# A change to a kernel

A Trainium2 kernel in raw Bass. Each change is traced through the code before it is run; then its result is given, and at the end why.

## The inputs

From the reference program:

~~~python
D_MODEL = 1024
BATCH = 1
SEQ = 256
DEPTH = 2
N_EVEN = (DEPTH + 1) // 2
N_ODD = DEPTH // 2
CONV_WIDTH = 4
NORM_EPS = 1e-6
LRU_WIDTH = D_MODEL
LRU_BLOCKS = 16
LRU_BLOCK = LRU_WIDTH // LRU_BLOCKS
LRU_C = 8.0
SSD_WIDTH = D_MODEL
SSD_HEAD_DIM = 64
SSD_HEADS = SSD_WIDTH // SSD_HEAD_DIM
SSD_GROUPS = 2
SSD_STATE = 128
SSD_CHUNK = 128
SSD_CONV_CH = SSD_WIDTH + 2 * SSD_GROUPS * SSD_STATE
REC_IN = 2 * LRU_WIDTH + SSD_WIDTH + SSD_CONV_CH + SSD_HEADS
REC_OUT = LRU_WIDTH + SSD_WIDTH
ATT_HEADS = 16
ATT_HEAD_DIM = D_MODEL // ATT_HEADS
ATT_WIDTH = ATT_HEADS * ATT_HEAD_DIM
ROPE_DIM = ATT_HEAD_DIM // 4
ROPE_THETA = 500000.0
DILATED_PATTERNS = ((128, 1), (512, 4), (2048, 16))
FFN_HIDDEN = -(-8 * D_MODEL // (3 * 256)) * 256
CHUNK = 64
Q_BLOCK = 128
MLA_HEADS = 8
MLA_Q_LORA = 512
MLA_KV_LORA = 256
MLA_NOPE = 128
MLA_ROPE = 64
MLA_V = 128
MLA_WIDTH = MLA_HEADS * MLA_V
ROPE_BASE = 10000.0
RWKV_HEAD = 64
RWKV_HEADS = D_MODEL // RWKV_HEAD
GLA_HEADS = 4
def setup_inputs(seed=0):
    out = dict(first_inputs(seed))
    for name, value in second_inputs(seed + 1).items():
        if name != "x":
            out[name + "_2"] = value
    return out
def setup_inputs(seed=0):
    import zlib
    import numpy as np
    out = dict(_drawn_inputs(seed))
    spreads = {}
    factors = {'lru_b_r': 8.0,
     'lru_b_i': 8.0,
     'att_norm': 3.026,
     'att_q_norm': 5.515,
     'att_k_norm': 5.918,
     'norm_post_2': 3.047,
     'rwkv_k_a_2': 4.559,
     'rwkv_r_k_2': 4.173}
    for name, (base, spread) in spreads.items():
        noise = np.random.default_rng([zlib.crc32(name.encode()), seed]).standard_normal(out[name].shape)
        drawn = base * np.exp(spread * noise) if base else spread * noise
        out[name] = jnp.asarray(drawn.astype(out[name].dtype))
    for name, factor in factors.items():
        out[name] = (out[name] * factor).astype(out[name].dtype)
    return out
~~~

## The kernel

This version passes the check below. Parts that the changes do not touch are left out, as marked.

~~~python
from contextlib import ExitStack
import numpy as np
import concourse.bass as bass
from concourse import mybir
F32 = mybir.dt.float32
F32R = mybir.dt.float32r
I32 = mybir.dt.int32
ALU = mybir.AluOpType
ACT = mybir.ActivationFunctionType
AX = mybir.AxisListType.X
P = 128
T = 256
TT = T // P
D = 1024
DK = D // P
# ... lines 16 to 19 left out
CH = 64
# ... lines 21 to 26 left out
    same = s // CH == t // CH
# ... lines 28 to 75 left out
    at, n = {}, 0
    for name, a in parts.items():
        at[name] = (n, n + a.shape[1])
# ... lines 79 to 90 left out
    at, pack, row = {}, 0, 0
# ... lines 92 to 94 left out
        at[name] = (pack, row, n)
# ... lines 96 to 108 left out
        self.sem, self.counts = sem, {}
    def due(self, eng, n=1):
        k = self.counts[id(eng)] = self.counts.get(id(eng), 0) + n
        return k
# ... lines 113 to 116 left out
        tile, full, free = self.banks[self.filled % len(self.banks)]
        self.filled += 1
        return tile, free, full.sem
    def empty(self):
        self.emptied += 1
        return self.banks[(self.emptied - 1) % len(self.banks)]
def program(nc, A, out, stop=None):
    with ExitStack() as ctx:
        def sem(name):
            return Count(ctx.enter_context(nc.semaphore(name)))
        def flat(x):
            return x.rearrange("p a b -> p (a b)")
# ... lines 129 to 139 left out
        def buf(*shape):
            n = int(np.prod(shape))
            at = place[0]
            place[0] += n
            assert place[0] <= AR, ("the arena is too small", place[0])
            v = common[:, at:at + n] if at < COMMON else arena[:, at - COMMON:at - COMMON + n]
            if len(shape) == 2:
                v = v.rearrange("p (a b) -> p a b", a=shape[0])
            if len(shape) == 3:
                v = v.rearrange("p (a b c) -> p a b c", a=shape[0], b=shape[1])
            return v
# ... lines 151 to 184 left out
        def col(name, i=0, n=1):
            name, _, l = name.partition("/")
            pack, row, rows = VEC_AT[name]
            at = pack * P + row + i + (int(l) * (rows // 2) if l else 0)
            return cols[:, at:at + n]
        X = buf(DK, T)
        H = buf(DK, T)
        STAT = buf(4, T)
        biases = buf(4)
# ... lines 194 to 248 left out
        MX, SM = [buf(TT) for _ in range(2)], [buf(TT) for _ in range(4)]
# ... lines 250 to 273 left out
        QN, KN, ZM, OM, SQM = (buf(DK, T) for _ in range(5))
# ... lines 275 to 277 left out
        MSC, MPR, MPT = ([buf(CAUSAL) for _ in range(n)] for n in (2, 3, 2))
        MMX, MSM = [buf(TT) for _ in range(2)], [buf(TT) for _ in range(3)]
# ... lines 280 to 284 left out
        GQ, GK, GE, GX, GY, GC, GD, KINV, KTE = (buf(4, T) for _ in range(9))
# ... lines 286 to 290 left out
        KTT = [[buf(4, P) for _ in range(2)], [flat(GY)[:, c * 512:c * 512 + 512].rearrange("p (a b) -> p a b", a=4) for c in range(2)]]
        AT = [buf(4, P), flat(GC)[:, 0:512].rearrange("p (a b) -> p a b", a=4)]
        GS = [None] + [buf(4, T) for _ in range(3)]
# ... lines 294 to 296 left out
        raw = [buf(DK, T + 1) for _ in range(3)]
        R_LOW = rounded(DK, T, at=aligned() + DK * T)
        KQ, KR_, V_ = buf(2, DK, T), buf(DK, T), buf(DK, T)
        KKDD, R = KQ[:, 0], KQ[:, 1]
# ... lines 301 to 306 left out
        INV_UB = [buf(2, 16, CH) for _ in range(TT)]
        KV_UV = [buf(2, 16, CH), flat(raw[0])[:, 0:2 * 16 * CH].rearrange("p (x h c) -> p x h c", x=2, h=16)]
        ST = [buf(DK, CH) for _ in range(2 * TT)]
        at_products = place[0]
        ZT, WT, BVT = buf(16, CH), buf(DK, P), buf(16, CH)
# ... lines 312 to 316 left out
        KAI = buf(8)
        assert place[0] <= AR
# ... lines 319 to 325 stand in the diff
        BDT, KDT, VTK, KKT = ([buf(D), None] for _ in range(4))
        after_tokens = place[0]
        AN[0], TURNED[0], GN[0] = (buf(16, CH) for _ in range(3))
        assert place[0] <= lent + HIGHS * UNIT + 2 * DK * T
        place[0] = after_tokens
        VTK[1], KKT[1], KDT[1] = (buf(D) for _ in range(3))
        BDT[1] = AN[1].rearrange("p h c -> p (h c)")
        KKD, BDF, BONUS = (x[:, :, 0:T] for x in raw)
        KFACTOR = flat(W2).rearrange("p (a b) -> p a b", a=DK)
        RK = KFACTOR
        UT = BVT
        IU, BQ = ([x.rearrange("p x (k e) c -> p k e x c", e=2) for x in pair] for pair in (INV_UB, KV_UV))
        ZR = BDF
# ... lines 339 to 349 left out
        vector_step, scalar_step = sem("vector_step_done"), sem("scalar_step_done")
        vbanks = Banks(psum[2:5], [sem(f"full_for_vector_{i}") for i in range(3)],
                       [sem(f"vector_emptied_{i}") for i in range(3)])
        abanks = Banks(psum[5:8], [sem(f"full_for_scalar_{i}") for i in range(3)],
                       [sem(f"scalar_emptied_{i}") for i in range(3)])
# ... lines 355 to 357 left out
        first_high, first_split = sem("stage_input_high"), sem("stage_input_split")
        direct_normed, direct_high, direct_split = sem("direct_normed"), sem("direct_high"), sem("direct_split")
# ... lines 360 to 366 stand in the diff
        bv_ready = sem("bv_ready")
        condition_ready = sem("condition_ready")
        conv_fronts_zeroed = sem("conv_fronts_zeroed")
        cumulated = sem("cumulated")
        decay_in = sem("decay_in")
        decay_out = sem("decay_out")
# ... lines 373 to 380 stand in the diff
        gla_sums = sem("gla_sums")
        head_normed = sem("head_normed")
        head_rms = sem("head_rms")
        head_squares = sem("head_squares")
# ... lines 385 to 388 left out
        inner_summed = sem("inner_summed")
# ... lines 390 to 399 left out
        lora_zeroed = sem("lora_zeroed")
# ... lines 401 to 408 stand in the diff
        merged = sem("merged")
# ... lines 410 to 418 left out
        rate_ready = sem("rate_ready")
# ... lines 420 to 428 stand in the diff
        ssd_operand = sem("ssd_operand")
# ... lines 430 to 452 left out
        def along(c, a, b):
            return c.unsqueeze(2).to_broadcast([P, a, b])
        def over(c, a, b):
            return c.unsqueeze(1).to_broadcast([P, a, b])
# ... lines 457 to 602 left out
        def take_units(eng, job, step, before=None, only=None):
            for i in range(job.n) if only is None else only:
                if before:
                    before(i)
                s = (job.at + i) % 2
                eng.wait_ge(unit_used.sem, job.done(i))
                step(i, psum[s].rearrange("p (a b) -> p a b", a=2), taken[s].sem, (job.at + i) // 2)
# ... lines 610 to 619 left out
        def two(dst, i, lo=0, n=T):
# ... lines 621 to 627 left out
        def keep(dst, func, lo=0):
            return lambda i, bank, done, rounds: act.activation(two(dst, i, lo), bank, func).then_inc(done, 1)
# ... lines 630 to 679 left out
        def gained_high_act(k, gain):
            act.activation(H_PARTS[0][:, k, :], X[:, k, :], ACT.Copy, scale=gain(k))\
# ... lines 682 to 687 left out
        def square_pair_act(i):
            act.activation(two(H, i), two(X, i), ACT.Square)\
# ... lines 690 to 702 left out
        def ffn_gain(l):
            return lambda k: col("ffn_norm", 8 * l + k)
        att_gain = lambda k: col("att_norm", k)
        def shift_act(l):
            for k in range(DK):
                act.wait_ge(scaled.sem, scaled.due(act))
                act.activation(HX[0][:, k, :], H[:, k, :], ACT.Identity, bias=MODS[l][:, k:k + 1])\
                   .then_inc(layer_high.sem, 1)
        def layer_raw_act(l):
            act.wait_ge(layer_split.sem, (DK + 1) * l + DK)
            for k in range(DK):
                act.activation(H[:, k, :], H[:, k, :], ACT.Identity, bias=MODS[l][:, k:k + 1])\
                   .then_inc(layer_raw.sem, 1)
        def head_sums_pe(sq, nt, banks, wait=True):
            if wait:
                pe.wait_ge(head_squares.sem, head_squares.due(pe))
            for k in range(0, nt, 2):
                bank, free, done = banks.fill()
                pe.wait_ge(free.sem, free.due(pe))
                pe.matmul(bank, ones64, flat(sq[:, k:k + 2, :]), start=True, stop=True).then_inc(done, 1)
        def turn_pe(pieces, banks):
            for i in range(0, len(pieces), 4):
                bank, free, done = banks.fill()
                pe.wait_ge(free.sem, free.due(pe))
                for n, x in enumerate(pieces[i:i + 4]):
                    last = pe.transpose(bank[:, n * P:n * P + P], x, ident)
# ... lines 729 to 739 stand in the diff
            dve.reciprocal(b, b)\
               .then_inc(vector_step.sem, 1)
# ... lines 742 to 760 left out
            dve.wait_ge(vector_step.sem, vector_step.due(dve))
            dve.scalar_tensor_tensor(dst, c, 2.0, b, ALU.mult, ALU.add)\
# ... lines 763 to 772 stand in the diff
            return lambda i, slot: [(slot[:, :, 0:c], v[:, k:k + DK, lo + i * P:lo + i * P + c])]
        def token_columns(w, lo):
            v = w.rearrange("(k p) n -> p k n", p=P)
            return lambda i, slot: [(slot, v[:, i % 2 * 4:i % 2 * 4 + 4, lo + i // 2 * COLS:lo + i // 2 * COLS + COLS])]
# ... lines 777 to 788 left out
        def ffn_loads(l):
            up = A["ffn_w_gate_up"][l].rearrange("(k p) n -> p k n", p=P)
            def loads(i, slot):
                lo = 0 if slot is WHOLE_UP[0] else FFN - COLS // 2
                return [(slot[:, 0:DK, :], up[:, :, bass.ds(i * (COLS // 2) + lo, COLS)])]
# ... lines 794 to 800 left out
        def second_jobs(l):
# ... lines 802 to 805 left out
            def columns(w, lo, c=P):
                v = w.rearrange("(k p) n -> p k n", p=P)
                return lambda i, slot: [(slot[:, :, 0:c], v[:, :, lo + i * P:lo + i * P + c])]
# ... lines 809 to 812 left out
            def kr_loads(i, slot):
                frm = wv[:, :, IN_AT["kr"]:IN_AT["kr"] + 64]
                return [(slot[:, :, 0:64], frm), (slot[:, :, 64:128], frm)]
            def gv_loads(i, slot):
                lo = IN_AT["gv"] + i // 2 * COLS
                return [(slot, wv[:, i % 2 * 4:i % 2 * 4 + 4, lo:lo + COLS])]
            def head_loads(v, kt, heads, lo, c):
                return lambda i, slot: [(slot[:, k, :].rearrange("p (h c) -> p h c", h=heads),
# ... lines 821 to 844 left out
        at = 0
# ... lines 846 to 849 left out
        at, job_of = 0, []
# ... lines 851 to 920 left out
        def attend_act(heads, sc, pr, pt, mx, sm, meanwhile):
            for i in range(heads + 4):
# ... lines 923 to 929 left out
                if i < heads:
                    act.wait_ge(scores_ready.sem, scores_ready.due(act))
                    n = i % 2
                    for t in range(TT):
                        sig = probs_ready if t else scalar_step
                        act.activation(pr[i % 3][:, ROWS[t]], sc[n][:, ROWS[t]], ACT.Exp, bias=mx[n][:, t:t + 1],
                            scale=-1.0, accum_out=sm[i % 3][:, t:t + 1])\
# ... lines 937 to 940 left out
        def pair_scores_of_heads_pe(p):
            pair = [vbanks.fill() for _ in range(2)]
            for _, free, _ in pair:
                pe.wait_ge(free.sem, free.due(pe))
            for t in range(TT):
                for e in range(2):
                    bank, _, done = pair[e]
# ... lines 948 to 1023 left out
        def attend_pairs_act():
            def exponentials(h):
                act.wait_ge(scores_ready.sem, scores_ready.due(act))
                for t in range(TT):
                    sig = probs_ready if t else scalar_step
                    act.activation(PR[h % 4][:, ROWS[t]], SC[h % 2][:, ROWS[t]], ACT.Exp, bias=MX[h % 2][:, t:t + 1],
                        scale=-1.0, accum_out=SM[h % 4][:, t:t + 1])\
# ... lines 1031 to 1327 left out
        def fill_both(banks):
            pair = [banks.fill() for _ in range(2)]
# ... lines 1330 to 1332 left out
        feat = [slice(e * CH, e * CH + CH) for e in range(2)]
# ... lines 1334 to 1372 left out
        def inverse_update_pe(t, half):
# ... lines 1374 to 1376 left out
            for n in range(4):
                k = half * 4 + n
                for c in range(2):
                    for e in range(2):
                        last = pe.matmul(bank[e][feat[c], n * CH:n * CH + CH], TURNED[t][feat[e], 2 * k + c, :], GN[t][feat[e], c * DK + k, :], start=True, stop=True)
                        if (n, c) == (3, 1):
                            last.then_inc(done[e], 1)
        def before_values_pe(t):
# ... lines 1385 to 1387 left out
            for e in range(2):
                for k in range(DK):
                    h = 2 * k + e
                    for c in range(2):
                        last = pe.matmul(bank[e][feat[c], k * CH:k * CH + CH], BQ[t][feat[c], k, e, 0, :],
                                         VTK[t][feat[c], h * CH:h * CH + CH], start=True, stop=True)
                last.then_inc(done[e], 1)
        def inverse_keys_pe(t):
            bank, done = fill_both(vbanks)
            for k in range(DK):
                for e in range(2):
                    h = 2 * k + e
                    for c in range(2):
                        last = pe.matmul(bank[c][feat[e], k * CH:k * CH + CH], KKT[t][feat[c], h * CH:h * CH + CH],
                                         IU[t][feat[c], k, e, 0, :], start=True, stop=True)
                        if (k, e) == (DK - 1, 1):
                            last.then_inc(done[c], 1)
        def inverse_values_pe(t):
            pe.wait_ge(bv_ready.sem, bv_ready.due(pe))
            bank, done = fill_both(vbanks)
            for e in range(2):
                for k in range(DK):
                    for c in range(2):
                        last = pe.matmul(bank[e][feat[c], k * CH:k * CH + CH], IU[t][feat[c], k, e, 0, :],
                                         BVT[feat[c], e * DK + k, :], start=True, stop=True)
                last.then_inc(done[e], 1)
        def state_values_pe(t, c):
            pe.wait_ge(state_ready.sem, state_ready.due(pe))
            bank, done = fill_both(vbanks)
            for k in range(DK):
                for e in range(2):
                    last = pe.matmul(bank[e][feat[c], k * CH:k * CH + CH], WT[feat[e], k, feat[c]], ST[2 * t + c][feat[e], k, :], start=True, stop=True)
                    if k == DK - 1:
                        last.then_inc(done[e], 1)
        def state_update_pe(t, c):
# ... lines 1423 to 1425 left out
            for k in range(DK):
                for e in range(2):
                    h = 2 * k + e
                    o = bank[feat[e], k * CH:k * CH + CH]
                    pe.matmul(o, BDT[t][feat[c], h * CH:h * CH + CH], UT[feat[c], e * DK + k, :], start=True, stop=False)
                    last = pe.matmul(o, KDT[t][feat[c], h * CH:h * CH + CH], VTK[t][feat[c], h * CH:h * CH + CH], start=False, stop=True)
            last.then_inc(done, 1)
# ... lines 1433 to 1457 stand in the diff
            tokens_pe(V_, 0)
# ... lines 1459 to 1482 left out
        def chunk_tiles_pe(j):
# ... lines 1484 to 1502 left out
            multiply_units(j["rz0"], range(1))
            inverse_values_pe(1)
            multiply_units(j["rz0"], range(1, 2))
# ... lines 1506 to 1508 left out
            multiply_units(j["rz0"], range(2, 3))
            state_update_pe(1, 0)
            multiply_units(j["rz0"], range(3, 4))
            state_values_pe(1, 1)
            multiply_units(j["rz1"], range(1))
            pe.wait_ge(u_ready.sem, u_ready.due(pe))
            tile_out_pe(1, lambda: multiply_units(j["rz1"], range(1, 2)))
            multiply_units(j["rz2"])
        def rwkv_pe(j):
# ... lines 1518 to 1527 left out
            head_sums_pe(SQR, DK, vbanks)
            multiply_units(j["v"], range(4))
            head_sums_pe(RK, DK, abanks)
            multiply_units(j["v"], range(4, 8))
# ... lines 1532 to 1540 stand in the diff
                bank, free, done = vbanks.fill()
                pe.wait_ge(free.sem, free.due(pe))
# ... lines 1543 to 1548 left out
        def gla_pe(j):
# ... lines 1550 to 1555 left out
            def turn_keys(t):
                turn_pe([KTE[:, h, t * P:t * P + P] for h in range(4)], abanks)
            def inner_scores(t):
                here = slice(t * P, t * P + P)
# ... lines 1560 to 1606 left out
        def _(_pe):
# ... lines 1608 to 1630 left out
        def take_in_v():
# ... lines 1632 to 1669 left out
            for k in range(0, DK, 2):
                bank, _, free = abanks.banks[k // 2 % len(abanks.banks)]
                dve.wait_ge(first_high.sem, first_high.due(dve, 2))
                for n in range(2):
                    dve.scalar_tensor_tensor(HX[1][:, k + n, :], bank[:, n * T:n * T + T], col("rec_norm", k + n),
# ... lines 1675 to 1679 left out
        def conv_streams_v():
            dve.tensor_scalar(LAMX, col("lru_lambda", 0, 8), -1.0, None, ALU.mult)\
# ... lines 1682 to 1705 left out
        def rec_v():
# ... lines 1707 to 1723 left out
            dve.wait_ge(inner_free.sem, inner_free.due(dve))
            ssd_decays_v(0, rec_gate.first + 6)
# ... lines 1726 to 1736 stand in the diff
            split_v(rec_zb.first)
            scan_v(range(0, 2))
# ... lines 1739 to 1815 left out
        def ssd_decays_v(t, through=None):
# ... lines 1817 to 2036 left out
        def square_heads_v(x, sq):
            dve.tensor_tensor(sq, x, x, ALU.mult)\
               .then_inc(head_squares.sem, 1)
            dve.wait_ge(head_squares.sem, head_squares.due(dve))
# ... lines 2041 to 2046 left out
        def norm_heads_v(x, gain):
            dve.wait_ge(head_rms.sem, head_rms.due(dve))
# ... lines 2049 to 2134 left out
        def merge_v(job, tmp, more, after=None):
# ... lines 2136 to 2145 left out
        def mla_v(j, l):
            n2 = lambda n: f"{n}_2/{l}"
# ... lines 2148 to 2218 left out
        def keep_v(dst, bank, free):
            dve.tensor_copy(dst, bank)\
               .then_inc(free.sem, 1)
            dve.wait_ge(free.sem, free.due(dve))
        by_head = "p (h c) -> p h c"
# ... lines 2224 to 2252 left out
        def later_scores_v(t, half):
            for e in range(2):
# ... lines 2255 to 2257 left out
                dve.tensor_tensor(BQ[t][:, half * 4:half * 4 + 4, e], bank.rearrange("p (h x c) -> p h x c", h=4, x=2), mask, ALU.mult)\
# ... lines 2259 to 2262 left out
        def before_values_v():
            for e in range(2):
                bank, full, free = vbanks.empty()
                dve.wait_ge(full.sem, full.due(dve))
                keep_v(BVT[:, e * DK:e * DK + DK, :], bank.rearrange(by_head, h=DK), free)
            dve.nop().then_inc(bv_ready.sem, 1)
        def inverse_keys_v():
            for c in range(2):
                bank, full, free = vbanks.empty()
                dve.wait_ge(full.sem, full.due(dve))
                keep_v(WT[:, :, c * CH:c * CH + CH], bank.rearrange(by_head, h=DK), free)
        def first_inverse_values_v():
            early, late = slice(0, CH), slice(CH, P)
            pair = [vbanks.empty() for _ in range(2)]
            for e in range(2):
                bank, full, free = pair[e]
                dve.wait_ge(full.sem, full.due(dve))
                dve.tensor_copy(UT[early, e * DK:e * DK + DK, :], bank[early].rearrange(by_head, h=DK))\
# ... lines 2281 to 2283 left out
            for e in range(2):
                bank, full, free = pair[e]
                keep_v(ZT[late, e * DK:e * DK + DK, :], bank[late].rearrange(by_head, h=DK), free)
            dve.nop().then_inc(w_ready.sem, 1)
        def inverse_values_v():
            for e in range(2):
                bank, full, free = vbanks.empty()
                dve.wait_ge(full.sem, full.due(dve))
                keep_v(ZT[:, e * DK:e * DK + DK, :], bank.rearrange(by_head, h=DK), free)
            dve.nop().then_inc(w_ready.sem, 1)
        def state_values_v(c):
            rows = slice(c * CH, c * CH + CH)
            for e in range(2):
                bank, full, free = vbanks.empty()
                dve.wait_ge(full.sem, full.due(dve))
                heads = slice(e * DK, e * DK + DK)
                dve.tensor_tensor(UT[rows, heads, :], bank[rows].rearrange(by_head, h=DK), ZT[rows, heads, :], ALU.add)\
# ... lines 2301 to 2303 left out
        def state_update_v(g):
            new = ST[g + 1]
            bank, full, free = vbanks.empty()
            dve.wait_ge(full.sem, full.due(dve))
            dve.tensor_tensor(new, bank.rearrange(by_head, h=DK), ST[g], ALU.add)\
               .then_inc(free.sem, 1)
            dve.wait_ge(free.sem, free.due(dve))
# ... lines 2311 to 2321 stand in the diff
            first_level_v(0, 1)
            begin_inverse_v(1)
# ... lines 2324 to 2339 left out
        def chunk_tiles_v():
# ... lines 2341 to 2346 left out
            tile_out_v(0)
            later_scores_v(1, 0)
# ... lines 2349 to 2354 stand in the diff
            state_values_v(1)
            tile_out_v(1)
        def rwkv_v(j, l):
            n2 = lambda n: f"{n}_2/{l}"
# ... lines 2359 to 2376 left out
            dve.scalar_tensor_tensor(sq1[:, 0, :], sq1[:, 0, :], col(n2("rwkv_mu"), 24), WL[:, 1:T + 1],
# ... lines 2378 to 2387 left out
            dve.tensor_tensor(KKD, KR_, along(col(n2("rwkv_k_k"), 0, 8), DK, T), ALU.mult)\
               .then_inc(vector_step.sem, 1)
            dve.wait_ge(vector_step.sem, vector_step.due(dve))
            dve.tensor_tensor(SQR, KKD, KKD, ALU.mult)\
               .then_inc(head_squares.sem, 1)
            dve.wait_ge(head_squares.sem, head_squares.due(dve))
# ... lines 2394 to 2401 left out
            dve.tensor_scalar(KAI, col(n2("rwkv_k_a"), 0, 8), -1.0, 1.0, ALU.mult, ALU.add)\
               .then_inc(vector_step.sem, 1)
            dve.wait_ge(vector_step.sem, vector_step.due(dve))
            for k in range(DK):
                dve.tensor_scalar(KFACTOR[:, k, :], AA[:, k, :], col(n2("rwkv_k_a"), k), KAI[:, k:k + 1],
# ... lines 2407 to 2422 left out
            mix_v(raw[1], R, DK, 0, l)
            dve.tensor_tensor(RK, R, KR_, ALU.mult)\
               .then_inc(vector_step.sem, 1)
            dve.wait_ge(vector_step.sem, vector_step.due(dve))
            dve.tensor_tensor(RK, RK, along(col(n2("rwkv_r_k"), 0, 8), DK, T), ALU.mult)\
               .then_inc(head_squares.sem, 1)
            dve.wait_ge(head_squares.sem, head_squares.due(dve))
            dve.wait_ge(head_rms.sem, head_rms.due(dve))
# ... lines 2431 to 2437 left out
            dve.tensor_tensor(R, R, E1, ALU.mult)\
# ... lines 2439 to 2456 left out
            dve.tensor_tensor(BONUS, RK, V_, ALU.mult)\
               .then_inc(vector_step.sem, 1)
            dve.wait_ge(vector_step.sem, vector_step.due(dve))
            dve.memset(flat(ST[0]), 0.0)\
               .then_inc(vector_step.sem, 1)
# ... lines 2462 to 2496 stand in the diff
            split_v(j["ro"].first + 1)
# ... lines 2498 to 2506 left out
        def gate_in_v(j, l):
            n2 = lambda n: f"{n}_2/{l}"
            dve.wait_ge(taken[0].sem, halves(0, j["gl"]))
            dve.wait_ge(taken[1].sem, halves(1, j["gl"]))
            for h in range(0, 4, 2):
                bank, full, free = vbanks.empty()
                dve.wait_ge(full.sem, full.due(dve))
                dve.tensor_tensor(GX[:, h:h + 2, :], bank.rearrange("p (a b) -> p a b", a=2),
                    along(col(n2("gla_b"), h, 2), 2, T), ALU.add)\
# ... lines 2516 to 2525 stand in the diff
            for h in range(4):
# ... lines 2527 to 2530 left out
            dve.tensor_tensor(flat(GD).rearrange("p (c t) -> p c t", t=CH), c4[:, :,
                CH - 1:CH].to_broadcast([P, 16, CH]), c4, ALU.subtract)\
               .then_inc(gla_sums.sem, 1)
            dve.wait_ge(gla_sums.sem, gla_sums.due(dve))
        def gla_v(j, l):
            n2 = lambda n: f"{n}_2/{l}"
# ... lines 2537 to 2573 left out
            def heads_of_tile(t):
                here = slice(t * P, t * P + P)
# ... lines 2576 to 2620 left out
        def layer_scales_v(l):
            n2 = lambda n: f"{n}_2/{l}"
# ... lines 2623 to 2635 left out
        def _(_v):
# ... lines 2637 to 2722 left out
        def gate_halves(first, last):
            take_units(act, rec_gate, keep(G, ACT.Copy), only=range(first, last))
        def z_halves(first, last):
            take_units(act, rec_zb, keep(Z[:, 2:], ACT.Copy), only=range(first, last))
# ... lines 2727 to 2731 left out
        def rec_act():
# ... lines 2733 to 2736 left out
            act.activation(AROW[:, 1, :], AROW[:, 1, :], ACT.Exp)\
# ... lines 2738 to 2746 left out
            for k in range(DK):
                bank, full, free = abanks.empty()
                act.wait_ge(full.sem, full.due(act))
                act.activation(RG[:, k, :], bank[:, 0:T], ACT.Sigmoid, bias=col("lru_b_r", k))\
                   .then_inc(scalar_step.sem, 1)
                act.wait_ge(scalar_step.sem, scalar_step.due(act))
                act.activation(IG[:, k, :], bank[:, T:], ACT.Sigmoid, bias=col("lru_b_i", k))\
# ... lines 2754 to 2757 left out
            for k in range(DK):
                act.activation(LRU_A[:, k, :], RG[:, k, :], ACT.Exp, scale=LAMN[:, k:k + 1])\
# ... lines 2760 to 2763 left out
            act.activation(flat(UU), flat(LRU_A), ACT.Square)\
               .then_inc(scalar_step.sem, 1)
            act.wait_ge(scalar_step.sem, scalar_step.due(act))
            for k in range(DK):
                act.activation(RG[:, k, :], RG[:, k, :], ACT.Tanh, scale=LAMD[:, k:k + 1])\
# ... lines 2769 to 2773 left out
            act.wait_ge(ssd_conv_done.sem, ssd_conv_done.due(act))
            act.activation(flat(XBC), flat(XBC), ACT.Silu)\
# ... lines 2776 to 2785 stand in the diff
            act.wait_ge(taken[1].sem, halves(1, rec_gate))
            act.activation(flat(G), flat(G), ACT.Gelu_apprx_tanh)\
# ... lines 2788 to 2790 left out
            take_units(act, rec_za, keep(Z, ACT.Copy))
            high_act(rec_zb.first + 2)
            act.wait_ge(decay_in.sem, decay_in.due(act))
            act.activation(LAST, LAST, ACT.Exp)\
               .then_inc(scalar_step.sem, 1)
            act.wait_ge(scalar_step.sem, scalar_step.due(act))
            act.activation(flat(SEG), flat(SEG), ACT.Exp)\
# ... lines 2798 to 2803 left out
            for k in range(DK):
                sig = direct_ready if k == DK - 1 else scalar_step
                act.activation(XD[:, k, :], XBC[:, k, :], ACT.Copy, scale=DCOL[:, k:k + 1])\
# ... lines 2807 to 2813 left out
            act.activation(flat(Z), flat(Z), ACT.Silu)\
# ... lines 2815 to 2817 left out
            act.activation(CA, col("c_2", 0, 8), ACT.Silu)\
# ... lines 2819 to 2822 left out
            act.activation(flat(ECS), flat(ECS), ACT.Exp)\
               .then_inc(scalar_step.sem, 1)
            act.wait_ge(scalar_step.sem, scalar_step.due(act))
            act.activation(flat(SEG), flat(SEG), ACT.Exp)\
               .then_inc(decay_out.sem, 1)
            act.wait_ge(decay_out.sem, decay_out.due(act))
            for k in range(0, DK, 2):
                act.wait_ge(gated.sem, gated.due(act))
                act.activation(UU[:, k:k + 2, :], XD[:, k:k + 2, :], ACT.Square)\
# ... lines 2832 to 2852 left out
        def head_scales_act(through=None):
# ... lines 2854 to 2861 left out
            act.activation(flat(RS), flat(RS), ACT.Exp, scale=-0.5)\
               .then_inc(head_rms.sem, 1)
            act.wait_ge(head_rms.sem, head_rms.due(act))
# ... lines 2865 to 2930 left out
        def rwkv_act(j, l):
            n2 = lambda n: f"{n}_2/{l}"
# ... lines 2933 to 2967 left out
            act.activation(flat(SQR), flat(SQR), ACT.Exp, scale=-0.5)\
               .then_inc(head_rms.sem, 1)
            act.wait_ge(head_rms.sem, head_rms.due(act))
# ... lines 2971 to 2978 left out
            take_units(act, j["v"], keep(raw[2], ACT.Copy, 1), only=range(2, 4))
            act.wait_ge(taken[0].sem, halves(0, j["mo"]))
            act.wait_ge(taken[1].sem, halves(1, j["mo"]))
            take_units(act, j["gb0"], keep(GT, ACT.Sigmoid))
# ... lines 2983 to 3010 left out
            keep_turned(VTK[0])
# ... lines 3012 to 3022 left out
            keep_turned(VTK[1])
            keep_turned(KKT[1])
            act.nop().then_inc(token_major.sem, 1)
# ... lines 3026 to 3059 stand in the diff
            act.activation(flat(GE), flat(GC), ACT.Exp, scale=1.0 / 16)\
               .then_inc(scalar_step.sem, 1)
            act.wait_ge(scalar_step.sem, scalar_step.due(act))
            act.activation(flat(GY), flat(GC), ACT.Exp, scale=-1.0 / 16)\
               .then_inc(scalar_step.sem, 1)
            act.wait_ge(scalar_step.sem, scalar_step.due(act))
            act.activation(flat(GD), flat(GD), ACT.Exp, scale=1.0 / 16)\
               .then_inc(scalar_step.sem, 1)
            act.wait_ge(scalar_step.sem, scalar_step.due(act))
            act.activation(EL, flat(GC).rearrange("p (c t) -> p c t", t=CH)[:, :, CH - 1], ACT.Exp,
                scale=1.0 / 16)\
# ... lines 3071 to 3074 left out
            take_units(act, j["gz"], keep(GZ, ACT.Silu), only=range(2))
            for t in range(TT):
                bank, full, free = abanks.empty()
                act.wait_ge(full.sem, full.due(act))
                for c in range(2):
                    sig = free if c else scalar_step
                    act.activation(flat(KTT[t][c]), bank, ACT.Copy, scale=half[:, c:c + 1])\
# ... lines 3082 to 3084 left out
            take_units(act, j["gz"], keep(GZ, ACT.Silu), only=range(2, 3))
            high_act(j["gc"].first + 1)
            take_units(act, j["gz"], keep(GZ, ACT.Silu), only=range(3, 4))
# ... lines 3088 to 3090 left out
            take_units(act, j["gc"], keep(GT, ACT.Sigmoid), high_before(j["gc"], 2))
# ... lines 3092 to 3094 left out
        def _(_a):
            for _, _, free in abanks.banks:
# ... lines 3097 to 3103 left out
            for l in range(2):
# ... lines 3105 to 3115 left out
                def square_and_scale(i, bank, done, rounds):
                    act.activation(two(SQM, i), bank, ACT.Square).then_inc(act_squares.sem, 1)
# ... lines 3118 to 3137 left out
        def _(_p):
# ... lines 3139 to 3171 left out
        def _(_s):
# ... lines 3173 to 3210 left out
~~~

## The check

Each version is built for the chip and then run in the instruction-level simulator with its race detector on. The run must end, and the outputs must be finite and agree with the reference within bounds. A version can fail by a data race, a semaphore race, a deadlock, NaN or inf, wrong values, a read of memory that it has not written, or a refusal by the build. The simulator fills memory that was never written with NaN and refuses most reads of bytes that still belong to an earlier tile. The race detector takes semaphore waits and drains, with what follows from them, as order. Queue order serves between TensorE's matmuls and transposes, except in the row-tile case below; on another engine it does not order a compute instruction's write after an earlier compute instruction's read, whatever the distance. It also counts as data races, when nothing orders them, two engines on one PSUM bank and 32-partition quadrant, reads included; two matmuls from different row tiles of one tiling mode into one bank and quadrant; and two Pool instructions in which different Q7 cores both read or both write the same 16 partitions, the cores being counted from each operand's start partition. A wait on an engine's compute instruction covers its earlier compute instructions. Most reads of SBUF or PSUM bytes last written under another tensor's name are refused, padding included.

## Change 1, to the kernel above

~~~diff
--- before.py
+++ after.py
@@ -319,7 +319,11 @@
         place[0] = after_preparation
         R_HIGH = rounded(DK, T)
         place[0] = tile_base
-        SQT, _, RST = (buf(DK, T) for _ in range(3))
+        ROWS_OUT = INV_UB[0].rearrange("p a h c -> p (a h c)").rearrange("p (g h c) -> p g h c", g=4, h=8)
+        row_scratch = KV_UV[0].rearrange("p a h c -> p (a h c)")
+        ROW_SQUARES = row_scratch[:, 0:1024].rearrange("p (g h c) -> p g h c", g=2, h=8)
+        ROW_MEANS = row_scratch[:, 1024:1056].rearrange("p (g h) -> p g h", g=4)
+        ROW_RSTD = row_scratch[:, 1056:1088].rearrange("p (g h) -> p g h", g=4)
         place[0] = lent
         AA, SW, CC = (buf(DK, T) for _ in range(3))
         place[0] = lent
@@ -360,7 +364,6 @@
         inner_used, direct_ready, gated = sem("inner_used"), sem("direct_ready"), sem("gated")
         conv_begun, lru_mixed, ssd_buffers_free = sem("conv_begun"), sem("lru_mixed"), sem("ssd_buffers_free")
         a_exp = sem("a_exp")
-        a_ready = sem("a_ready")
         angles_ready = sem("angles_ready")
         biases_set = sem("biases_set")
         branch_ready = sem("branch_ready")
@@ -373,8 +376,7 @@
         decay_steps = sem("decay_steps")
         decays = sem("decays")
         fronts_zeroed = sem("fronts_zeroed")
-        gate_in = sem("gate_in")
-        gate_out = sem("gate_out")
+        function_in, function_out = sem("function_in"), sem("function_out")
         gla_exps = sem("gla_exps")
         gla_operands = sem("gla_operands")
         gla_states = sem("gla_states")
@@ -401,8 +403,6 @@
         lru_conv_done = sem("lru_conv_done")
         lru_functions = sem("lru_functions")
         lru_gates = sem("lru_gates")
-        lru_root = sem("lru_root")
-        lru_root_in = sem("lru_root_in")
         lru_weights_landed = sem("lru_weights_landed")
         lru_weights_zeroed = sem("lru_weights_zeroed")
         merge_ready = sem("merge_ready")
@@ -420,9 +420,9 @@
         rms_ready = sem("rms_ready")
         rows_landed = sem("rows_landed")
         scores_ready = sem("scores_ready")
+        rows_centered, rows_squared, rows_summed = sem("rows_centered"), sem("rows_squared"), sem("rows_summed")
+        rows_normed, rows_turned = sem("rows_normed"), sem("rows_turned")
         second_begins = sem("second_begins")
-        softplus_exp = sem("softplus_exp")
-        softplus_in = sem("softplus_in")
         squares_ready = sem("squares_ready")
         act_squares, squares_added = sem("act_squares"), sem("squares_added")
         ssd_conv_done = sem("ssd_conv_done")
@@ -729,11 +729,11 @@
                 last.then_inc(done, 1)
         def softplus_v(x, a, b, c, dst, meanwhile=None):
             dve.scalar_tensor_tensor(a, x, -1.0, x, ALU.mult, ALU.min)\
-               .then_inc(softplus_in.sem, 1)
-            dve.wait_ge(softplus_in.sem, softplus_in.due(dve))
+               .then_inc(function_in.sem, 1)
+            dve.wait_ge(function_in.sem, function_in.due(dve))
             if meanwhile:
                 meanwhile()
-            dve.wait_ge(softplus_exp.sem, softplus_exp.due(dve))
+            dve.wait_ge(function_out.sem, function_out.due(dve))
             dve.tensor_scalar(b, a, 2.0, None, ALU.add)\
                .then_inc(vector_step.sem, 1)
             dve.wait_ge(vector_step.sem, vector_step.due(dve))
@@ -763,10 +763,10 @@
                .then_inc(vector_step.sem, 1)
             dve.wait_ge(vector_step.sem, vector_step.due(dve))
         def softplus_act(a):
-            act.wait_ge(softplus_in.sem, softplus_in.due(act))
+            act.wait_ge(function_in.sem, function_in.due(act))
             act.activation(a, a, ACT.Exp)\
-               .then_inc(softplus_exp.sem, 1)
-            act.wait_ge(softplus_exp.sem, softplus_exp.due(act))
+               .then_inc(function_out.sem, 1)
+            act.wait_ge(function_out.sem, function_out.due(act))
         w_in, w_qkv = A["rec_w_in"][0], A["att_w_qkv"][0]
         def unit_columns(w, lo, c=P, k=0):
             v = w.rearrange("(k p) n -> p k n", p=P)
@@ -1433,25 +1433,39 @@
         def tile_out_pe(t, meanwhile):
             rd = tile_of(R, t)
             bank, done = fill_both(vbanks)
-            for k in range(DK):
+            for k in range(0, DK, 2):
                 for e in range(2):
-                    for n in range(2):
-                        o = bank[n][feat[e], k * CH:k * CH + CH]
-                        pe.matmul(o, UT[feat[n], e * DK + k, :], IU[t][feat[n], k, e, 1, :], start=k == 0, stop=False, skip_group_check=True)
+                    slot = slice((k + e) * CH, (k + e) * CH + CH)
+                    for m in range(2):
+                        for n in range(2):
+                            pe.matmul(bank[n][feat[m], slot], IU[t][feat[n], k + m, e, 1, :], UT[feat[n], e * DK + k + m, :],
+                                      start=k == 0 and e == 0, stop=False, skip_group_check=True)
                 for e in range(2):
-                    for n in range(2):
-                        h = 2 * k + e
-                        o = bank[n][feat[e], k * CH:k * CH + CH]
-                        last = pe.matmul(o, VTK[t][feat[n], h * CH:h * CH + CH], BQ[t][feat[n], k, e, 1, :], start=False, stop=False, skip_group_check=True)
+                    slot = slice((k + e) * CH, (k + e) * CH + CH)
+                    for m in range(2):
+                        h = 2 * (k + m) + e
+                        for n in range(2):
+                            last = pe.matmul(bank[n][feat[m], slot], BQ[t][feat[n], k + m, e, 1, :], VTK[t][feat[n], h * CH:h * CH + CH],
+                                             start=False, stop=False, skip_group_check=True)
             last.then_inc(inner_summed.sem, 1)
             meanwhile()
             pe.wait_ge(inner_summed.sem, inner_summed.due(pe))
-            for n in range(2):
-                for k in range(DK):
-                    for e in range(2):
-                        o = bank[n][feat[e], k * CH:k * CH + CH]
-                        last = pe.matmul(o, ST[2 * t + n][feat[e], k, :], rd[feat[e], k, feat[n]], start=False, stop=True, skip_group_check=True)
-                last.then_inc(done[n], 1)
+            for e in range(2):
+                for n in range(2):
+                    for k in range(0, DK, 2):
+                        slot = slice((k + e) * CH, (k + e) * CH + CH)
+                        for m in range(2):
+                            last = pe.matmul(bank[n][feat[m], slot], rd[feat[e], k + m, feat[n]], ST[2 * t + n][feat[e], k + m, :],
+                                             start=False, stop=True, skip_group_check=True)
+                    if e:
+                        last.then_inc(done[n], 1)
+                if e == 0:
+                    last.then_inc(inner_summed.sem, 1)
+                    pe.wait_ge(inner_summed.sem, inner_summed.due(pe))
+        def turn_rows_pe():
+            pe.wait_ge(rows_normed.sem, rows_normed.due(pe, 4))
+            for g in range(4):
+                turn_pe([ROWS_OUT[:, g, 2 * n:2 * n + 2, :].rearrange("p h c -> p (h c)") for n in range(4)], abanks)
         def both_inverses_pe(meanwhile):
             lower_scores_pe(0)
             pair_scores_pe(BDF, 0, 0)
@@ -1532,9 +1546,8 @@
             multiply_units(j["gb0"])
             pe.wait_ge(tile_operands.sem, tile_operands.due(pe))
             chunk_tiles_pe(j)
-            head_sums_pe(R, DK, vbanks)
             multiply_units(j["gq"], range(2))
-            head_sums_pe(SQT, DK, abanks)
+            turn_rows_pe()
             multiply_units(j["gq"], range(2, 4))
             pe.wait_ge(lora_weights.sem, lora_weights.due(pe, 16))
             for h in range(0, 4, 2):
@@ -1726,11 +1739,11 @@
             split_v(rec_gate.through())
             dve.wait_ge(lru_functions.sem, lru_functions.due(dve))
             dve.scalar_tensor_tensor(flat(UU), flat(UU), 1.0, flat(RG), ALU.add, ALU.mult)\
-               .then_inc(lru_root_in.sem, 1)
-            dve.wait_ge(lru_root_in.sem, lru_root_in.due(dve))
+               .then_inc(function_in.sem, 1)
+            dve.wait_ge(function_in.sem, function_in.due(dve))
             split_v(rec_za.through())
             ssd_tokens_v(0)
-            dve.wait_ge(lru_root.sem, lru_root.due(dve))
+            dve.wait_ge(function_out.sem, function_out.due(dve))
             dve.tensor_tensor(UU, UU, IG, ALU.mult)\
                .then_inc(inner_used.sem, 1)
             dve.wait_ge(inner_used.sem, inner_used.due(dve))
@@ -2311,11 +2324,36 @@
             dve.tensor_tensor(new, new, ECEND[:, :, g:g + 1].to_broadcast([P, DK, CH]), ALU.mult)\
                .then_inc(state_ready.sem, 1)
             dve.wait_ge(state_ready.sem, state_ready.due(dve))
+        def along_rows(x):
+            return x.unsqueeze(2).to_broadcast([P, 8, CH])
         def tile_out_v(t):
+            pair = [vbanks.empty() for _ in range(2)]
             for n in range(2):
-                bank, full, free = vbanks.empty()
+                bank, full, free = pair[n]
                 dve.wait_ge(full.sem, full.due(dve))
-                keep_v(R[:, :, t * P + n * CH:t * P + n * CH + CH], bank.rearrange(by_head, h=DK), free)
+                dve.tensor_reduce(ROW_MEANS[:, 2 * t + n, :], bank.rearrange(by_head, h=DK), axis=AX, op=ALU.add)\
+                   .then_inc(vector_step.sem, 1)
+            dve.wait_ge(vector_step.sem, vector_step.due(dve, 2))
+            means = ROW_MEANS[:, 2 * t:2 * t + 2, :]
+            dve.tensor_scalar(means, means, -1.0 / 64, None, ALU.mult)\
+               .then_inc(vector_step.sem, 1)
+            dve.wait_ge(vector_step.sem, vector_step.due(dve))
+            for n in range(2):
+                bank, full, free = pair[n]
+                dve.tensor_tensor(ROWS_OUT[:, 2 * t + n], bank.rearrange(by_head, h=DK), along_rows(ROW_MEANS[:, 2 * t + n, :]), ALU.add)\
+                   .then_inc(free.sem, 1)
+                dve.wait_ge(free.sem, free.due(dve))
+                dve.nop().then_inc(rows_centered.sem, 1)
+        def row_squares_v(t):
+            for n in range(2):
+                dve.wait_ge(rows_squared.sem, rows_squared.due(dve))
+                dve.tensor_reduce(ROW_RSTD[:, 2 * t + n, :], ROW_SQUARES[:, n], axis=AX, op=ALU.add)\
+                   .then_inc(rows_summed.sem, 1)
+        def norm_rows_v():
+            dve.wait_ge(head_rms.sem, head_rms.due(dve))
+            for g in range(4):
+                dve.tensor_tensor(ROWS_OUT[:, g], ROWS_OUT[:, g], along_rows(ROW_RSTD[:, g, :]), ALU.mult)\
+                   .then_inc(rows_normed.sem, 1)
         def both_inverses_v():
             begin_inverse_v(0)
             first_level_v(0, 0)
@@ -2349,6 +2387,7 @@
             later_scores_v(1, 1)
             before_values_v()
             inverse_keys_v()
+            row_squares_v(0)
             inverse_values_v()
             state_values_v(0)
             state_update_v(2)
@@ -2462,35 +2501,21 @@
             dve.wait_ge(vector_step.sem, vector_step.due(dve))
             dve.nop().then_inc(tile_operands.sem, 1)
             chunk_tiles_v()
-            dve.nop().then_inc(head_squares.sem, 1)
-            dve.wait_ge(head_squares.sem, head_squares.due(dve))
-            for k in range(0, DK, 2):
-                bank, full, free = vbanks.empty()
-                dve.wait_ge(full.sem, full.due(dve))
-                dve.scalar_tensor_tensor(flat(R[:, k:k + 2, :]), bank, -1.0 / 64, flat(R[:, k:k + 2,
-                    :]), ALU.mult, ALU.add)\
-                   .then_inc(free.sem, 1)
-                dve.wait_ge(free.sem, free.due(dve))
-            dve.tensor_tensor(SQT, R, R, ALU.mult)\
-               .then_inc(head_squares.sem, 1)
-            dve.wait_ge(head_squares.sem, head_squares.due(dve))
-            dve.wait_ge(head_rms.sem, head_rms.due(dve))
-            dve.tensor_tensor(R, R, RST, ALU.mult)\
-               .then_inc(vector_step.sem, 1)
-            dve.wait_ge(vector_step.sem, vector_step.due(dve))
+            row_squares_v(1)
+            norm_rows_v()
+            dve.wait_ge(rows_turned.sem, rows_turned.due(dve, 4))
             for k in range(DK):
-                dve.tensor_scalar(R[:, k, :], R[:, k, :], col(n2("rwkv_ln_w"), k), col(n2("rwkv_ln_b"),
-                    k), ALU.mult, ALU.add)\
+                dve.scalar_tensor_tensor(R[:, k, :], R[:, k, :], col(n2("rwkv_ln_w"), k), BONUS[:, k, :], ALU.mult, ALU.add)\
                    .then_inc(vector_step.sem, 1)
-                dve.wait_ge(vector_step.sem, vector_step.due(dve))
-            dve.tensor_tensor(R, R, BONUS, ALU.add)\
-               .then_inc(vector_step.sem, 1)
-            dve.wait_ge(vector_step.sem, vector_step.due(dve))
+                weighted = vector_step.due(dve)
+            dve.wait_ge(vector_step.sem, weighted)
             dve.wait_ge(taken[0].sem, halves(0, j["rz2"]))
             dve.wait_ge(taken[1].sem, halves(1, j["rz2"]))
-            dve.tensor_tensor(R, R, ZR, ALU.mult)\
-               .then_inc(vector_step.sem, 1)
-            dve.wait_ge(vector_step.sem, vector_step.due(dve))
+            for k in range(DK):
+                dve.scalar_tensor_tensor(R[:, k, :], R[:, k, :], col(n2("rwkv_ln_b"), k), ZR[:, k, :], ALU.add, ALU.mult)\
+                   .then_inc(vector_step.sem, 1)
+                gated_rows = vector_step.due(dve)
+            dve.wait_ge(vector_step.sem, gated_rows)
             split_piece_v(R_HIGH, R_LOW, R, 0, DK, branch_ready)
             dve.wait_ge(branch_ready.sem, branch_ready.due(dve))
             gate_in_v(j, l)
@@ -2516,10 +2541,10 @@
                    .then_inc(free.sem, 1)
                 dve.wait_ge(free.sem, free.due(dve))
             dve.scalar_tensor_tensor(flat(GE), flat(GX), -1.0, flat(GX), ALU.mult, ALU.min)\
-               .then_inc(gate_in.sem, 1)
-            dve.wait_ge(gate_in.sem, gate_in.due(dve))
+               .then_inc(function_in.sem, 1)
+            dve.wait_ge(function_in.sem, function_in.due(dve))
         def gate_sums_v():
-            dve.wait_ge(gate_out.sem, gate_out.due(dve))
+            dve.wait_ge(function_out.sem, function_out.due(dve))
             dve.scalar_tensor_tensor(GX, GX, 0.0, GE, ALU.min, ALU.subtract)\
                .then_inc(vector_step.sem, 1)
             dve.wait_ge(vector_step.sem, vector_step.due(dve))
@@ -2776,10 +2801,10 @@
                .then_inc(xbc_ready.sem, 1)
             act.wait_ge(xbc_ready.sem, xbc_ready.due(act))
             gate_halves(2, 3)
-            act.wait_ge(lru_root_in.sem, lru_root_in.due(act))
+            act.wait_ge(function_in.sem, function_in.due(act))
             act.activation(flat(UU), flat(UU), ACT.Sqrt)\
-               .then_inc(lru_root.sem, 1)
-            act.wait_ge(lru_root.sem, lru_root.due(act))
+               .then_inc(function_out.sem, 1)
+            act.wait_ge(function_out.sem, function_out.due(act))
             gate_halves(3, 4)
             high_act(rec_zb.first)
             act.wait_ge(taken[0].sem, halves(0, rec_gate))
@@ -3026,34 +3051,48 @@
             keep_turned(KDT[1])
             keep_turned(BDT[1])
             act.nop().then_inc(token_major.sem, 1)
+            def square_rows(t):
+                if t:
+                    act.wait_ge(rows_summed.sem, rows_summed.due(act, 2))
+                for n in range(2):
+                    act.wait_ge(rows_centered.sem, rows_centered.due(act))
+                    act.activation(ROW_SQUARES[:, n], ROWS_OUT[:, 2 * t + n], ACT.Square)\
+                       .then_inc(rows_squared.sem, 1)
             take_units(act, j["gb1"], keep(GT[:, 4:], ACT.Sigmoid))
+            square_rows(0)
             take_units(act, j["gb2"], keep(GT[:, 6:], ACT.Sigmoid))
-            for n, at in (("rz0", 0), ("rz1", 4), ("rz2", 6)):
+            for n, at in (("rz0", 0), ("rz1", 4)):
                 take_units(act, j[n], keep(ZR[:, at:], ACT.Silu))
+            square_rows(1)
+            take_units(act, j["rz2"], keep(ZR[:, 6:], ACT.Silu))
             logarithms_act()
-            for k in range(0, DK, 2):
+            act.wait_ge(rows_summed.sem, rows_summed.due(act, 2))
+            act.activation(ROW_RSTD, ROW_RSTD, ACT.Ln, bias=biases[:, 1:2], scale=1.0 / 64)\
+               .then_inc(scalar_step.sem, 1)
+            act.wait_ge(scalar_step.sem, scalar_step.due(act))
+            act.activation(ROW_RSTD, ROW_RSTD, ACT.Exp, scale=-0.5)\
+               .then_inc(head_rms.sem, 1)
+            act.wait_ge(head_rms.sem, head_rms.due(act))
+            for g in range(4):
                 bank, full, free = abanks.empty()
                 act.wait_ge(full.sem, full.due(act))
-                act.activation(flat(RST[:, k:k + 2, :]), bank, ACT.Ln, bias=biases[:, 1:2],
-                    scale=1.0 / 64)\
+                act.activation(R[:, :, g * CH:g * CH + CH], bank.rearrange("p (k c) -> p k c", k=DK), ACT.Copy)\
                    .then_inc(free.sem, 1)
                 act.wait_ge(free.sem, free.due(act))
-            act.activation(flat(RST), flat(RST), ACT.Exp, scale=-0.5)\
-               .then_inc(head_rms.sem, 1)
-            act.wait_ge(head_rms.sem, head_rms.due(act))
+                act.nop().then_inc(rows_turned.sem, 1)
         def gla_act(j, l):
             act.dma_start(G2[0:16, :], A["gla_w2_2"][l]).then_inc(lora_weights.sem, 16)
             act.activation(HX[0], H, ACT.Copy)\
                .then_inc(layer_high_again.sem, 1)
             take_units(act, j["gq"], keep(GQ, ACT.Copy))
             take_units(act, j["gk"], keep(GK, ACT.Copy), high_before(j["gk"], 4), only=range(1))
-            act.wait_ge(gate_in.sem, gate_in.due(act))
+            act.wait_ge(function_in.sem, function_in.due(act))
             act.activation(flat(GE), flat(GE), ACT.Exp)\
                .then_inc(scalar_step.sem, 1)
             act.wait_ge(scalar_step.sem, scalar_step.due(act))
             act.activation(flat(GE), flat(GE), ACT.Ln, bias=biases[:, 2:3])\
-               .then_inc(gate_out.sem, 1)
-            act.wait_ge(gate_out.sem, gate_out.due(act))
+               .then_inc(function_out.sem, 1)
+            act.wait_ge(function_out.sem, function_out.due(act))
             take_units(act, j["gk"], keep(GK, ACT.Copy), high_before(j["gk"], 3), only=range(1, 2))
             high_act(j["ro"].first + 3)
             act.wait_ge(gla_sums.sem, gla_sums.due(act))
~~~

### Trace

1. The hunks in order.
   - Buffers: `SQT`, `RST` go; `ROWS_OUT` views `INV_UB[0]`; `ROW_SQUARES`, `ROW_MEANS`, `ROW_RSTD` view `KV_UV[0]`.
   - Semaphores: `a_ready` goes; three in/out pairs (softplus, lru_root, gate) become `function_in`/`function_out`; five `rows_*` are added.
   - `softplus_v`, `softplus_act`: renames.
   - `tile_out_pe`: operands swapped, slots regrouped, state part split by `e`. `turn_rows_pe` is new.
   - `rwkv_pe`: two `head_sums_pe` go, `turn_rows_pe` comes.
   - `rec_v`: renames.
   - `tile_out_v` rewritten; `row_squares_v`, `norm_rows_v` new; `row_squares_v(0)` in `chunk_tiles_v`.
   - `rwkv_v` tail: norm, weight, bonus and gate rewritten.
   - `gate_in_v`, `gate_sums_v`, `rec_act`: renames.
   - `rwkv_act` tail: squares, small Ln/Exp, four copies into `R`. `gla_act`: renames.

2. Views. `INV_UB[0]` has 2·16·64 = 2048 elements, and 4·8·64 = 2048. `KV_UV[0]` has 2048 too: squares 0–1023 (2·8·64), means 1024–1055, rstd 1056–1087. All are disjoint and inside one arena tensor, so no name changes hands. `place[0]` is reset to `lent` right after, so removing buffers moves nothing later.

3. Are `IU[0]` and `BQ[0]` still being read when these views are first written? They are views of the same two buffers. The last printed readers are the inner sums of `tile_out_pe(0)`. The first write is the reduce into `ROW_MEANS`, after `dve.wait_ge(full.sem, ...)` on bank 0, whose increment is on a later TensorE matmul, and a wait covers earlier ones. Tile 1 uses `IU[1]` and `BQ[1]`, the latter in `raw[0]`. Closed.

4. Does `tile_out_pe` mix row tiles in a bank? Inner part: operands at `feat[n]`, output `bank[n][feat[m], slot]`, so bank 0 gets row tile 0 and bank 1 row tile 1 only. The two values of `m` are column tiles, which the Trainium skill's PSUM page allows in one bank. State part: `e=0` sends row tile 0 into both banks, after a wait on `inner_summed` placed on the last inner matmul. Then `e=0`'s last increments `inner_summed` again and a second wait precedes row tile 1. Two increments and two `due` per call balance. `done[n]` fires only with `e=1`, after the final write into that bank.

5. Start flags. `start` holds for k=0, e=0: one matmul per (n, m), each writing 64 partitions, two quadrants. Each clears its bank and quadrants once, before anything else lands there; slots 1–7 then overwrite on clear bits and later ones add, as the Trainium skill's PSUM page states. First trip: slots 0, 1 for k=0; middle k=4: slots 4, 5; last k=6: 6, 7. All eight are covered.

6. Layout. The product is now `IU.T @ UT`: partitions m·64+time, columns channels, slot k+e holding head 2(k+m)+e. `VTK` uses `h = 2 * (k + m) + e`, and `rd`/`ST` use `feat[e], k + m`: consistent. `turn_rows_pe` transposes slots 2n and 2n+1: partition becomes e·64+channel, column n·128+m·64+time. Read as `(k c)`, k=2n+m. That goes to `R[:, k, g*64 + c]` with g=2t+n, so time is t·128+n·64+c. The old layout returns.

7. `tile_out_v`. Both banks are waited full, two reduces step `vector_step` by 2 and `due(dve, 2)` matches. Means are scaled in place and waited. Each add takes one PSUM input and one SBUF broadcast, legal on VectorE. `free` is incremented only on the last reader of each bank, waited, then a `nop` raises `rows_centered`: the data is complete when it fires.

8. Squares handshake. ACT waits `rows_centered` 1, 2 and raises `rows_squared` 1, 2; DVE waits each and reduces, raising `rows_summed` to 2. `square_rows(1)` waits `rows_summed` 2 before overwriting `ROW_SQUARES`, which closes the overwrite. Then 3, 4; ACT waits 4 before Ln on all 32 columns of `ROW_RSTD`. Increment 3 cannot precede the wait for 2, since it needs `rows_squared` 3. DVE makes no wait on its own reduce, but its next use follows `head_rms`, which follows ACT's wait.

9. Can it lock? `square_rows(0)` stands after the `gb1` takes and blocks `gb2`. PE may run ahead into the two slots, so `gb2`'s two units fit; `rz0` unit 0 is printed just before `inverse_values_pe(1)`. DVE's order puts `tile_out_v(0)` ahead of tile 1's scores and values, so with the shared bank order `tile_out_pe(0)` comes earlier. The exact place lies in lines left out. DVE at `row_squares_v(0)` has already drained inverse keys and raised `bv_ready`, so PE is not held by it at `inverse_values_pe(1)`. `square_rows(1)` follows the `rz1` takes, and `tile_out_pe(1)` needs only `rz1` units 0 and 1. `rz2` units then fill a freed slot. No cycle appears.

10. End of the chain. PE issues `gq` 0–1 (slot freed by the `rz1` take), then waits `rows_normed` 4. DVE reaches that after `head_rms`, which ACT raises after `rz2`. ACT then empties four abanks; PE fills four, as many as the removed sums. The removed vbank fills and empties are four and four. Two `head_squares` increments and two PE waits vanish together; `head_rms` keeps one of each.

11. Does ACT's copy into `R` meet a reader? `rd` reads are earlier TensorE work, and the bank's full wait covers them. DVE reads `R` after `rows_turned` 4, raised only after each copy's own wait. `norm_rows_v` rewrites `ROWS_OUT` after ACT's squares, seen through `rows_squared`. Any later buffer over these bytes written by ACT or DVE follows the turn through the same waits.

12. Values. Sum times -1/64 added, squares summed, Ln with scale 1/64 and the same bias, Exp at -0.5: the same norm. R·w+BONUS, then (R+b)·ZR, equals the old expression. The k slices are disjoint, and the waits take the last count of eight.

13. Merged semaphores. Could a wait take another function's increment? DVE follows each `function_in` with its `function_out` wait before the next one (`split_v` and `ssd_tokens_v` stand between for the root, `gate_sums_v` closes the gate). So ACT must already have served them in that order under separate names, and counts line up. What `meanwhile` runs is not printed.

14. No fault is found. The riskiest new access is row tile 1 entering the same bank and quadrants after row tile 0 in the state part, which the second wait on `inner_summed` closes; next is `ROW_MEANS` over `BQ[0]`, closed by the full wait. The forecast is a pass, with residual risk in the unprinted placement of `tile_out_pe(0)`.

Verdict before the run: it passes the check (chance of passing: 84 in 100).

### Result

The version passed the check.

## Why change 1 passed

A near version failed with a data race:

~~~text
PsumBankConflict: PSUM bank conflict (core 0): PE WRITE(bank2) and the earlier PE WRITE(bank2) both use PSUM bank 2, partitions 0-31, and nothing orders them: the earlier instruction is PE instruction #7869 and engine PE is only synchronized with PE instructions through #7860. PSUM collision: two Tensor Engine matmuls from different row tiles (stationary operands at SBUF partitions 0 and 64, tiling mode 64x64) write the same PSUM bank quadrant (partitions 0-63 and 0-63) without ordering. The PE array runs different row tiles of one tiling mode concurrently; on trn2 this is NRT error 1004 (PSUM_COLLISION) at 4 or more fp32 columns per matmul and silently wrong sums at 1-2 columns.
[cut]
~~~

From that version to this one:

~~~diff
--- before.py
+++ after.py
@@ -1451,12 +1451,16 @@
             meanwhile()
             pe.wait_ge(inner_summed.sem, inner_summed.due(pe))
-            for n in range(2):
-                for k in range(0, DK, 2):
-                    for m in range(2):
-                        for e in range(2):
-                            slot = slice((k + e) * CH, (k + e) * CH + CH)
+            for e in range(2):
+                for n in range(2):
+                    for k in range(0, DK, 2):
+                        slot = slice((k + e) * CH, (k + e) * CH + CH)
+                        for m in range(2):
                             last = pe.matmul(bank[n][feat[m], slot], rd[feat[e], k + m, feat[n]], ST[2 * t + n][feat[e], k + m, :],
                                              start=False, stop=True, skip_group_check=True)
-                last.then_inc(done[n], 1)
+                    if e:
+                        last.then_inc(done[n], 1)
+                if e == 0:
+                    last.then_inc(inner_summed.sem, 1)
+                    pe.wait_ge(inner_summed.sem, inner_summed.due(pe))
         def turn_rows_pe():
             pe.wait_ge(rows_normed.sem, rows_normed.due(pe, 4))
~~~

The easiest break is in the state part of `tile_out_pe`. The new form puts time on the output partitions, so each bank collects `feat[m]` column tiles while the contraction runs over `feat[e]`. The operands `rd[feat[e], ...]` and `ST[...][feat[e], ...]` start at SBUF partition 0 for e=0 and 64 for e=1, which are two row tiles, and both write the same `bank[n][feat[m], ...]`.

The near version put `for e in range(2)` innermost, so neighbouring matmuls came from different row tiles into one bank with no wait. Its message names that: stationary operands at SBUF partitions 0 and 64, mode 64x64, partitions 0-63, PSUM bank 2. The exact pair is likely an e=0 and an e=1 matmul of that loop.

In the passing version `e` is outermost, and between the halves stand `last.then_inc(inner_summed.sem, 1)` and `pe.wait_ge(inner_summed.sem, inner_summed.due(pe))`. That wait covers all e=0 writes. The earlier wait after `meanwhile()` does the same for the inner sums, whose row tile follows `n`. The rule, that row tiles are not ordered by queue, is in the check's text, the message and the Trainium skill's PSUM page.

On a chip. No chip run of this version is shown, and a pass in the simulator leaves that open.

The trace in hindsight. Step 4 decided it: it found that `e` selects the row tile and that a second wait on `inner_summed` parts the halves. The pass settles the doubt in step 9 about the unprinted place of `tile_out_pe(0)` and the one in step 13 about `meanwhile`, for the simulator's run. Steps 3, 9 and 13 rested partly on left-out lines; step 13 inferred the old order from separate names. Recounted: 2·16·64 = 4·8·64 = 2048, the scratch ends at 1088, slots run 0 to 7, `inner_summed` rises twice and is waited twice per call, and `rows_summed` is waited at 2 and 4.

To carry over. When a matmul's operands are swapped or its loop reordered, list for each PSUM bank and quadrant the start partitions of the stationary operands that write it; where they differ within a tiling mode, look for a wait or an explicit drain between the row tiles.
